# A change to a kernel

A Trainium2 kernel in raw Bass. Each change is traced through the code before it is run; then its result is given, and at the end why.

## The inputs

From the reference program:

~~~python
D_MODEL = 1024
BATCH = 1
SEQ = 128
DEPTH = 2
DEC_BATCH = 1
DEC_SEQ = 512
PAST_LEN = 128
GRID_W = 64
EPS = 1e-6
Q_BLOCK = 128
ROPE_BASE = 10000.0
CHUNK = 128
SG_WIDTH = 512
SG_GROUPS = 8
SG_GROUP_DIM = SG_WIDTH // SG_GROUPS
DIFF_HEADS = 4
DIFF_HEAD_DIM = 64
DIFF_WIDTH = DIFF_HEADS * 2 * DIFF_HEAD_DIM
NA_HEADS = 8
NA_HEAD_DIM = 64
NA_WIDTH = NA_HEADS * NA_HEAD_DIM
NA_WIN_R = 8
NA_WIN_C = 16
FNET_GROUPS = 4
FNET_WIDTH = D_MODEL
FNET_GROUP_DIM = FNET_WIDTH // FNET_GROUPS
N_BRANCH = 4
IN_SIZES = (SG_WIDTH, SG_WIDTH, SG_WIDTH,
            DIFF_WIDTH, DIFF_WIDTH, DIFF_WIDTH, DIFF_WIDTH,
            NA_WIDTH, NA_WIDTH, NA_WIDTH, NA_WIDTH,
            FNET_WIDTH, N_BRANCH * D_MODEL)
IN_WIDTH = sum(IN_SIZES)
IN_SPLITS = tuple(int(v) for v in np.cumsum(IN_SIZES)[:-1])
kernel_name = "hybrid_diffusion_gated_branches_step"
~~~

The reference program's inputs, by name, type and shape:

~~~text
x_prompt: float32 [1, 128, 1024]
x_sample: float32 [1, 512, 1024]
cache_diff_k: float32 [1, 2, 128, 4, 128]
cache_diff_v: float32 [1, 2, 128, 4, 128]
cache_na_k: float32 [1, 2, 128, 8, 64]
cache_na_v: float32 [1, 2, 128, 8, 64]
c: float32 [1, 1024]
c_ctx: float32 [1024]
w_mod: float32 [2, 1024, 3072]
b_mod: float32 [2, 3072]
g_pre: float32 [2, 1024]
g_post: float32 [2, 1024]
w_in: float32 [2, 1024, 10752]
sg_norm_g: float32 [2, 512]
sg_w: float32 [2, 8, 128, 128]
sg_b: float32 [2, 8, 128]
diff_lam_q1: float32 [2, 64]
diff_lam_k1: float32 [2, 64]
diff_lam_q2: float32 [2, 64]
diff_lam_k2: float32 [2, 64]
diff_subln_g: float32 [2, 128]
na_rpb: float32 [2, 8, 15, 31]
w_proj_sg: float32 [2, 512, 1024]
w_proj_diff: float32 [2, 512, 1024]
w_proj_na: float32 [2, 512, 1024]
w_proj_fnet: float32 [2, 1024, 1024]
w_out: float32 [2, 1024, 1024]
~~~

## The kernel

This version passes the check below. Parts that the changes do not touch are left out, as marked.

~~~python
from contextlib import ExitStack
import concourse.bass as bass
from concourse import mybir
F32 = mybir.dt.float32
F32R = mybir.dt.float32r
ALU = mybir.AluOpType
ACT = mybir.ActivationFunctionType
AX_X = mybir.AxisListType.X
P = 128
D_MODEL = 1024
DEPTH = 2
SEQ = 128
DEC = 512
NTOK = DEC + SEQ
TILES = NTOK // P
KT = D_MODEL // P
HALF = NTOK // 2
DH = 64
EPS = 1e-6
SLOT = 1024
# ... lines 21 to 37 left out
SIGNALS = {
    ("XS",): {"xss": 1},
    ("Xa",): {"epsd": 1, "powd": 1},
    ("Xb",): {"xn": 1},
    ("MOD",): {"chain": 2},
    ("DK", 0): {"moddot": 2, "modk": 2},
# ... lines 44 to 56 stand in the diff
    ("LSG",): {"load": 48},
    ("VS",): {"xss": 1, "epsd": 1, "powd": 1},
    ("VN",): {"tfree": 1},
    ("F", "sgg"): {"dready": 1, "free": 1, "tanhd": 1},
    ("F", "sgu"): {"dready": 1, "free": 1},
    ("SG",): {"acthi": 1, "actlo": 1, "dready": 1, "free": 1, "zfull": 1},
    ("LAT",): {"load": 64},
# ... lines 64 to 76 stand in the diff
    ("T", "dv", 2): {"used": 1},
    ("QT", "dk", True): {"qtfree": 1, "qtready": 1, "store": 16},
    ("T", "dv", 3): {"tfree": 5, "tready": 5},
    ("VO",): {"store": 16},
    ("S", "diff", False, 0): {"expd": 1, "nmax": 1, "sready": 1},
# ... lines 82 to 139 left out
def interleave(units, fillers):
    out, put, at, places = [], 0, 0, units.count(None)
# ... lines 142 to 194 left out
def layer_middle(l):
    T = lambda name: [("T", name, p) for p in range(4)]
    s = []
    dm = iter([("DM", n) for n in range(DEFERRED)] if l == 0 else [])
    some = lambda n: [d for _, d in zip(range(n), dm)]
    for f in range(4):
# ... lines 201 to 209 stand in the diff
    rest = interleave(differential(), parts([("F", "dgate", f) for f in range(4)] + branch(0)))
# ... lines 211 to 224 stand in the diff
    last = branch(2)
    for c in range(2):
# ... lines 227 to 235 left out
    s += [("MX", k) for k in range(6, KT)] + [("FENCE",), ("LEND",)]
    return s + T("wo0")
def plan():
    out = []
# ... lines 240 to 256 stand in the diff
                add(l, ("T", "sgv", 3, j))
            add(l, ("VS", j))
            if j:
                add(l, ("VN", j - 1))
        add(l, ("VN", TILES - 1), *layer_middle(l))
# ... lines 262 to 276 stand in the diff
def variant(step):
    k = step[0]
# ... lines 279 to 309 left out
class Plan:
    def __init__(self):
        self.seq = plan()
        self.steps = [s for _, s in self.seq]
        self.layer = [l for l, _ in self.seq]
        self.at = {(l, s): i for i, (l, s) in enumerate(self.seq)}
# ... lines 316 to 319 left out
        self.first_of_slot, self.last_of_slot = {}, {}
        chunk = {}
        for i, (l, step) in enumerate(self.seq):
# ... lines 323 to 345 left out
            elif i in self.slot:
                self.last_of_slot[self.slot[i]] = i
# ... lines 348 to 358 stand in the diff
        for n in range(slot):
            while waiting and waiting[0][0] <= n:
                self.stream.append(waiting.pop(0)[1])
            self.stream.append(("W", n))
# ... lines 363 to 368 left out
        self.unit = {(s[0], s[1], s[2]): s for s in self.steps if s[0] in ("S", "TP", "PV")}
        self.before, total = [], {}
# ... lines 371 to 378 left out
        step = self.steps[i]
# ... lines 380 to 391 left out
PLAN = Plan()
# ... lines 393 to 400 left out
class Count:
    def __init__(self):
        self.i, self.mine, self.passed = 0, {}, {}
    def at(self, i):
        self.i, self.mine = i, {}
    def own(self, name):
        self.mine[name] = self.mine.get(name, 0) + 1
        return PLAN.before[self.i].get(name, 0) + self.mine[name]
    def before(self, name):
        return PLAN.before[self.i].get(name, 0)
    def step(self, name, step=None, k=None, layer=None):
        layer = PLAN.layer[self.i] if layer is None else layer
        i = self.i if step is None else PLAN.at[layer, step]
        return PLAN.before[i].get(name, 0) + (PLAN.signals(i).get(name, 0) if k is None else k)
# ... lines 415 to 420 left out
def program(nc, A, O):
    with ExitStack() as ctx:
# ... lines 423 to 458 left out
        stats = sb("stats", [P, 4, 2, 8])
# ... lines 460 to 465 left out
        R1 = overlay(8704, [("X", [P, TILES, D_MODEL])],
                     [("vn", [P, TILES, 512]), ("wsT", [P, 8, P]), ("bsb", [P, 4, P]), ("gvb", [P, 512]),
                      ("sgate", [P, 2, NTOK])],
                     [("QT", [P, 4, NTOK]), ("KTt", [P, 4, NTOK]), ("cK", [P, 4, P]), ("V", [P, TILES, 512]),
                      ("cV", [P, 512])],
                     [("tabs", [P, TABS["width"]]), ("AB", [P, 3, GROUPS, 257]), ("ABn", [P, GROUPS, P + 1]),
# ... lines 472 to 478 stand in the diff
                     [("xres", [P, TILES, D_MODEL]), ("junk", [P, D_MODEL]), ("hz", [P, D_MODEL])])
        X, vn, wsT, bsb, gvb, sgate = (R1[n] for n in ("X", "vn", "wsT", "bsb", "gvb", "sgate"))
# ... lines 481 to 487 stand in the diff
        flat = mixed[:].rearrange("p k t -> p (k t)")
        rows = flat[:, 2 * SLOT:4 * SLOT].rearrange("p (c k) -> p c k", c=2)
# ... lines 490 to 495 left out
        def held(layer):
            return bufs[layer % 2], bufs[1 - layer % 2]
        veps, rstd = stats[:, 0, 0, :], stats[:, 0, 1, :]
        XST, VST, YST = 1, 2, 3
        both = diag[:].rearrange("p k c -> p (k c)")
        less, more = both[:, 0:FOLDED], both[:, 512:512 + FOLDED]
        def tab(name, rows=P):
# ... lines 503 to 509 left out
        ps = ctx.enter_context(nc.psum_tensor("ps", [P, 8, 512], F32))
        sems = {n: ctx.enter_context(nc.semaphore(n)) for n in SEMS}
# ... lines 512 to 521 left out
            return ap.rearrange("p (b r a) -> p r b a", r=8, a=8)
        def by_rows(ap):
            return ap.rearrange("p (r b a) -> p r b a", b=8, a=8)
# ... lines 525 to 530 stand in the diff
                sp.dma_start(X[:, j, :], A["x_sample"][j * P:(j + 1) * P, :] if j < 4 else A["x_prompt"]).then_inc(sems[f"xload{j}"], 16)
            count = Count()
            def load_entry(e):
                if e >= RAWS:
                    kind, n = PLAN.stream[e - RAWS]
                    if kind == "W":
                        sp.wait_ge(sems["lo"], n + 1)
                    else:
                        sp.wait_ge(sems["dmod"], 2 * (n + 1))
                sp.dma_start(raw[:, e % RAWS, :], A["wstream"][e]).then_inc(sems[f"raw{e % RAWS}"], 16)
            for j in range(4, 4 + len(FIRST)):
                sp.dma_start(staged(j), A["w_mod"][:, j, :]).then_inc(sems[f"wm{j - 4}"], 16)
# ... lines 543 to 554 left out
        def _(pool):
# ... lines 556 to 565 left out
                pool.tensor_tensor(out, src, neghalf[:, 0:out.shape[-1]], ALU.pow).then_inc(sems["powd"], 1)
                pool.wait_ge(sems["powd"], count.own("powd"))
# ... lines 568 to 572 left out
            for i, (layer, step) in enumerate(PLAN.seq):
# ... lines 574 to 583 left out
                    pool.wait_ge(sems["xss"], count.step("xss"))
                    root(VST, j, ss[:, 1, j:j + 1], 512)
                elif kind == "Ya":
# ... lines 587 to 598 stand in the diff
            for name, n in count.phase(PLAN.last):
                pool.wait_ge(sems[name], n)
        @block.scalar
# ... lines 602 to 618 stand in the diff
                    e = PLAN.entry["W", s]
                    act_e.wait_ge(sems[f"raw{e % RAWS}"], 16 * (e // RAWS + 1))
# ... lines 621 to 623 left out
                    act_e.activation(whi[:, s % SPLITS, :], raw[:, e % RAWS, :], ACT.Copy).then_inc(sems["hi"], 1)
# ... lines 625 to 627 left out
                def operand_hi(kt, src, dst, scale=1.0):
                    act_e.activation(dst[:, 0, kt, :], src, ACT.Copy, scale=scale).then_inc(sems["acthi"], 1)
# ... lines 630 to 633 left out
                for i, (layer, step) in enumerate(PLAN.seq):
# ... lines 635 to 637 left out
                    hT, act = held(layer)
# ... lines 639 to 643 left out
                    elif kind == "XS":
                        j = step[1]
                        if layer == 0:
                            act_e.wait_ge(sems[f"xload{j}"], 16)
# ... lines 648 to 658 stand in the diff
                        tok = slice(j * P, (j + 1) * P)
# ... lines 660 to 666 stand in the diff
                                                   bias=modv[:, k, c:c + 1], scale=amul[:, k, c:c + 1])
                        ins.then_inc(sems["hfree"], 1)
                        act_e.wait_ge(sems["hfree"], count.own("hfree"))
                        act_e.wait_ge(sems["hfreed"], count.step("hfreed"))
                        act_e.activation(hT[:, 0, :, tok], h3, ACT.Copy).then_inc(sems["hhi"], 1)
                        act_e.wait_ge(sems["hhi"], count.own("hhi"))
                    elif kind == "HK":
                        k = step[1]
# ... lines 675 to 681 stand in the diff
                                             scale=amul[:, k, c:c + 1]).then_inc(sems["hfree"], 1)
                            act_e.wait_ge(sems["hfree"], count.own("hfree"))
                        act_e.activation(hT[:, 0, k, :], h[:, 0:NTOK], ACT.Copy).then_inc(sems["hhi"], 1)
                        act_e.wait_ge(sems["hhi"], count.own("hhi"))
# ... lines 686 to 689 left out
                    elif kind == "LSG":
                        act_e.wait_ge(sems["htp"], count.before("htp"))
                        if layer:
                            act_e.wait_ge(sems["store"], count.before("store"))
# ... lines 694 to 705 left out
                    elif kind == "LFN":
                        load(tabs[:], A["dft"])
                    elif kind == "VS":
                        j = step[1]
# ... lines 710 to 715 stand in the diff
                        act_e.activation(dst[:, :, j * P:(j + 1) * P],
                                         ps[:, 6 + j % 2, :].rearrange("p (h t) -> p h t", h=4), ACT.Copy,
                                         scale=0.125 if step[1] == "dq" else 1.0).then_inc(sems["qtfree"], 1)
# ... lines 719 to 721 left out
                    elif kind == "VO":
                        if step[1] == "nv":
                            act_e.wait_ge(sems[PLAN.free(layer, ("VT", 3))], count.step(PLAN.free(layer, ("VT", 3)), ("VT", 3)))
                        load(O["new_diff_v" if step[1] == "dv" else "new_na_v"][layer], V[:, 4, :], "store")
                    elif kind == "KO":
                        act_e.wait_ge(sems["qtready"], count.step("qtready"))
                        act_e.activation(nko[:], ps[:, 6, :], ACT.Copy).then_inc(sems["kout"], 1)
                        act_e.wait_ge(sems["kout"], count.own("kout"))
                        load(O["new_na_k"][layer], nko[:], "store")
                    elif kind == "F":
                        name, f = step[1], step[2]
                        act_e.wait_ge(sems["dready"], count.step("dready"))
                        if name in ("nq", "nk", "nv"):
                            dst = {"nq": QT, "nk": KTt, "nv": G}[name]
                            scale = 0.125 if name == "nq" else 1.0
# ... lines 737 to 744 left out
                            act_e.activation(dst[:, f, DEC:NTOK], ps[:, 2 * b + 1, DEC - HALF:HALF], ACT.Copy,
                                             scale=scale).then_inc(sems[f"free{b}"], 1)
# ... lines 747 to 770 left out
                            act_e.wait_ge(sems["chain"], count.step("chain", ("FB", g - 1), 2))
# ... lines 772 to 836 left out
                            act_e.wait_ge(sems["tready"], count.step("tready", k=j + 1))
# ... lines 838 to 840 left out
                        act_e.wait_ge(sems["tready"], count.step("tready"))
# ... lines 842 to 849 left out
        def _(dve):
# ... lines 851 to 857 left out
            dve.scalar_tensor_tensor(rows, rows_t, 1.0, rows, ALU.add, ALU.mult).then_inc(sems["rows"], 1)
            dve.wait_ge(sems["rows"], 1)
            dve.wait_ge(sems["early"], 32)
            dve.tensor_scalar(bmod1[:], bmod[:, 0, KT:2 * KT], 1.0, None, ALU.add).then_inc(sems["rows"], 1)
            dve.wait_ge(sems["rows"], 2)
# ... lines 863 to 867 left out
            if True:
# ... lines 869 to 873 left out
                for i, (layer, step) in enumerate(PLAN.seq):
# ... lines 875 to 877 left out
                    hT, act = held(layer)
# ... lines 879 to 883 left out
                        dve.wait_ge(sems["hfree"], count.before("hfree"))
                        dve.tensor_tensor(modv[:, 0:2 * KT, :], mod3, bmod[:, layer, 0:2 * KT].unsqueeze(2).to_broadcast([P, 2 * KT, 2]),
                                          ALU.add).then_inc(sems["chain"], 1)
                        dve.wait_ge(sems["chain"], count.own("chain"))
                        dve.scalar_tensor_tensor(amul[:], modv[:, KT:2 * KT, :], 1.0,
                                                 gpre[:, layer, :].unsqueeze(2).to_broadcast([P, KT, 2]), ALU.add, ALU.mult).then_inc(sems["chain"], 1)
                        dve.wait_ge(sems["chain"], count.own("chain"))
# ... lines 891 to 893 left out
                                          bmod[:, layer, 2 * KT:3 * KT].unsqueeze(2).to_broadcast([P, KT, 2]), ALU.add).then_inc(sems["chain"], 1)
                        dve.wait_ge(sems["chain"], count.own("chain"))
                        dve.tensor_tensor(ggate[:], modv[:, 2 * KT:3 * KT, :],
                                          gpost[:, layer, :].unsqueeze(2).to_broadcast([P, KT, 2]), ALU.mult).then_inc(sems["chain"], 1)
                        dve.wait_ge(sems["chain"], count.own("chain"))
# ... lines 899 to 933 left out
                            dve.tensor_tensor(lam[:, l, 6:7], lam[:, l, 1:2], lam[:, l, 0:1], ALU.subtract).then_inc(sems["chain"], 1)
                            dve.wait_ge(sems["chain"], count.own("chain"))
                            dve.tensor_tensor(lam[:, l, 6:7], lam[:, l, 6:7], lam[:, l, 4:5], ALU.subtract).then_inc(sems["chain"], 1)
                            dve.wait_ge(sems["chain"], count.own("chain"))
                            dve.tensor_scalar(subln[:, l:l + 1], subln[:, l:l + 1], lam[:, l, 5:6], 0.5, ALU.mult, ALU.mult).then_inc(sems["chain"], 1)
                            dve.wait_ge(sems["chain"], count.own("chain"))
                    elif kind == "Xa":
                        j = step[1]
                        dve.wait_ge(sems["xss"], count.step("xss", ("XS", j)))
                        dve.tensor_scalar(stats[:, XST, 0, j:j + 1], ss[:, 0, j:j + 1], 1.0 / D_MODEL, EPS, ALU.mult, ALU.add).then_inc(sems["epsd"], 1)
                        dve.wait_ge(sems["epsd"], count.own("epsd"))
                    elif kind == "Ya":
# ... lines 946 to 948 left out
                        dve.tensor_scalar(stats[:, YST, 0, j:j + 1], ss[:, 2, j:j + 1], 1.0 / D_MODEL, EPS, ALU.mult, ALU.add).then_inc(sems["epsd"], 1)
                        dve.wait_ge(sems["epsd"], count.own("epsd"))
                    elif kind == "H":
                        j = step[1]
                        c = int(j == TILES - 1)
                        tok = slice(j * P, (j + 1) * P)
                        h3 = hz[j % 2].rearrange("p (k t) -> p k t", k=KT)
                        dve.wait_ge(sems["htp"], count.step("htp"))
                        for k in range(4, KT):
                            ins = dve.tensor_scalar(h3[:, k, :], ps[:, 5 + (2 * j + 1) % 3, (k - 4) * P:(k - 3) * P],
# ... lines 959 to 968 stand in the diff
                        dve.wait_ge(sems["xn"], count.own("xn"))
                    elif kind == "VN":
                        j = step[1]
                        dve.wait_ge(sems["load"], count.step("load", ("LSG",)))
                        dve.wait_ge(sems["powd"], count.step("powd", ("VS", j)))
                        dve.scalar_tensor_tensor(vn[:, j, :], ps[:, j, :], stats[:, VST, 1, j:j + 1], gvb[:],
                                                 ALU.mult, ALU.mult).then_inc(sems["tfree"], 1)
                        dve.wait_ge(sems["tfree"], count.own("tfree"))
                    elif kind == "T" and step[:3] == ("T", "wo1", 3):
# ... lines 978 to 980 left out
                        dve.tensor_tensor(X[:, j, 512:1024], ps[:, j, :], grow[:, c, 512:1024], ALU.mult).then_inc(sems["tfree"], 1)
                        dve.wait_ge(sems["tfree"], count.own("tfree"))
                    elif kind == "T" and step[2] == 3 and len(step) == 3:
                        name = step[1]
# ... lines 985 to 992 stand in the diff
                            elif name == "wo0":
                                c = int(j == TILES - 1)
                                dve.wait_ge(sems["xss"], count.step("xss", k=j + 1))
                                dve.tensor_tensor(X[:, j, 0:512], src, grow[:, c, 0:512], ALU.mult).then_inc(sems["tfree"], 1)
                                dve.wait_ge(sems["tfree"], count.own("tfree"))
                            else:
# ... lines 999 to 1006 stand in the diff
                                dve.tensor_tensor(rt[:, 0, :].rearrange("p (g c) -> p g c", g=8), v8,
                                                  ropeC[:, j, :].unsqueeze(1).to_broadcast([P, 8, DH]), ALU.mult).then_inc(sems["chain"], 1)
                                dve.wait_ge(sems["chain"], count.own("chain"))
                                s5 = src.rearrange(grp, g=8, a=2, b=2)
                                r5 = rt[:, 1, :].rearrange(grp, g=8, a=2, b=2)
                                t4 = ropeS[:, j, :].rearrange("p (a b i) -> p a b i", a=2, b=2)
                                for h in range(2):
# ... lines 1014 to 1025 stand in the diff
                        name, f = step[1], step[2]
                        if name in ("dgate", "ngate", "sgg", "fgate"):
                            dst = {"sgg": sgate[:, f % 2, :], "fgate": fgate[:, f % 2, :]}.get(name, G[:, f % 4, :])
# ... lines 1029 to 1083 left out
                                                         esum[:, slot:slot + 1], ALU.mult, ALU.mult).then_inc(sems["chain"], 1)
                                dve.wait_ge(sems["chain"], count.own("chain"))
# ... lines 1086 to 1099 left out
                            dve.tensor_scalar(yb[:, f % 2, t, :], out_pv, rsum[:, r:r + 1], None, ALU.mult).then_inc(sems["pvfree"], 1)
                            dve.wait_ge(sems["pvfree"], count.own("pvfree"))
                        else:
                            dve.tensor_scalar(yb[:, f % 2, t, hh * 64:hh * 64 + 64], ps[:, 6 + u % 2, SPAN:SPAN + 64],
                                              rsum[:, r:r + 1], 0.5, ALU.mult, ALU.mult).then_inc(sems["pvfree"], 1)
                            dve.wait_ge(sems["pvfree"], count.own("pvfree"))
# ... lines 1106 to 1110 left out
                            dve.tensor_scalar(z3, y3, SHRINK, CLAMP, ALU.mult, ALU.min).then_inc(sems["chain"], 1)
                            dve.wait_ge(sems["chain"], count.own("chain"))
                            dve.tensor_scalar(z3, z3, -CLAMP, None, ALU.max).then_inc(sems["chain"], 1)
                            dve.wait_ge(sems["chain"], count.own("chain"))
                            dve.tensor_tensor(z[:], z[:], z[:], ALU.mult).then_inc(sems["chain"], 1)
                            dve.wait_ge(sems["chain"], count.own("chain"))
                        elif part == 1:
                            dve.tensor_reduce(ss[:, 0, 0:TILES], z3, AX_X, ALU.add).then_inc(sems["chain"], 1)
                            dve.wait_ge(sems["chain"], count.own("chain"))
                            dve.tensor_scalar(finite[:, 0:TILES], ss[:, 0, 0:TILES], OVERFLOW, None, ALU.is_lt).then_inc(sems["chain"], 1)
                            dve.wait_ge(sems["chain"], count.own("chain"))
                            dve.tensor_scalar(ss[:, 0, 0:TILES], ss[:, 0, 0:TILES], OVERFLOW, 1.0 / (SHRINK * SHRINK * P),
                                              ALU.min, ALU.mult).then_inc(sems["chain"], 1)
                            dve.wait_ge(sems["chain"], count.own("chain"))
# ... lines 1125 to 1127 left out
                            dve.wait_ge(sems["powd"], count.step("powd", ("NR", "diff", f, 1)))
                            dve.tensor_tensor(rstd[:, 0:TILES], rstd[:, 0:TILES], finite[:, 0:TILES], ALU.mult).then_inc(sems["chain"], 1)
# ... lines 1130 to 1134 left out
                    elif kind == "YT":
                        gate, kt = G[:, step[2], :], step[2] + (4 if step[1] == "diff" else 0)
# ... lines 1137 to 1180 left out
                    elif kind == "FB":
# ... lines 1182 to 1187 left out
                        for half in range(2):
# ... lines 1189 to 1206 left out
                            kt = 2 * g + half
# ... lines 1208 to 1247 left out
        def _(pe):
# ... lines 1249 to 1259 left out
            if True:
# ... lines 1261 to 1265 left out
                for i, (layer, step) in enumerate(PLAN.seq):
# ... lines 1267 to 1269 left out
                    hT, act = held(layer)
# ... lines 1271 to 1279 left out
                    if kind == "H":
                        j = step[1]
                        pe.wait_ge(sems["xn"], count.step("xn", ("Xb", j)))
                        for a in range(2):
# ... lines 1284 to 1286 left out
                            for k in range(4):
                                at = (4 * a + k) * P
                                ins = pe.transpose(ps[:, 5 + (2 * j + a) % 3, k * P:(k + 1) * P], normed(layer, j)[:, at:at + P], ident[:])
                            ins.then_inc(sems["htp"], 1)
                    elif kind == "HK":
                        k = step[1]
                        if k == 0:
                            pe.wait_ge(sems["xn"], count.step("xn", ("Xb", TILES - 1)))
                            pe.wait_ge(sems["modk"], count.step("modk", ("DK", 0)))
                        if k >= 2:
                            pe.wait_ge(sems["hfree"], count.step("hfree", ("HK", k - 2)))
                        for j in range(TILES):
                            if j == 4 and k:
                                pe.wait_ge(sems["hfree"], count.step("hfree", ("HK", k - 1), 1))
                            ins = pe.transpose(ps[:, 7, 0:P] if j == 4 else ps[:, 5 + k % 2, j * P:(j + 1) * P],
                                               X[:, j, k * P:(k + 1) * P], ident[:])
                            if j >= 3:
# ... lines 1304 to 1310 stand in the diff
                            ins = three(ps[:, j, :], hT[:, 0, kt, tok], hT[:, 1, kt, tok], hi[:, cols], lo[:, cols], kt == 0, kt == KT - 1)
                            if kt == KT - 1:
                                ins.then_inc(sems["tready"], 1)
                        if kt % 2 and kt < KT - 1:
                            ins.then_inc(sems["used"], 1)
# ... lines 1316 to 1322 stand in the diff
                            pe.wait_ge(sems["tfree"], count.step("tfree", ("T", "wo0", 3), j + 1))
                        for k in range(2):
                            kt, tok = 2 * part + k, slice(j * P, (j + 1) * P)
                            cols = slice(k * 512, (k + 1) * 512)
                            ins = three(ps[:, j, :], hT[:, 0, kt, tok], hT[:, 1, kt, tok], hi[:, cols], lo[:, cols],
                                        kt == 0, kt == KT - 1)
                        if part == 3:
                            ins.then_inc(sems["tready"], 1)
                        elif j == TILES - 1:
                            ins.then_inc(sems["used"], 1)
                    elif kind == "T":
                        part = step[2]
                        for j in range(TILES):
                            if part == 0:
                                if j in (0, 2) and count.before(f"free{j // 2}"):
                                    pe.wait_ge(sems[f"free{j // 2}"], count.before(f"free{j // 2}"))
# ... lines 1339 to 1344 left out
                            for k in range(2):
                                kt = 2 * part + k
                                tok = slice(j * P, (j + 1) * P)
# ... lines 1348 to 1354 left out
                    elif kind in ("F", "M", "P", "PART"):
                        whole = step[1] if kind == "PART" else step
                        small = whole[0] == "P" and whole[1] < 3
                        src, base, at, ks = (act if whole[0] == "P" else hT), 0, 0, KT
                        if small:
                            base, at, ks = 4 * (whole[1] % 2), 4 * (whole[2] % 2), 4
# ... lines 1361 to 1453 left out
                    elif kind == "PV":
# ... lines 1455 to 1458 left out
                        if name == "na" and t == 4 and hh == 0:
                            pe.wait_ge(sems[PLAN.free(layer, ("VT", f))], count.step(PLAN.free(layer, ("VT", f)), ("VT", f)))
# ... lines 1461 to 1474 left out
                    elif kind == "YT":
                        f = step[2]
# ... lines 1477 to 1483 stand in the diff
                            if step[1] == "na" and t == 3:
                                ins = pe.transpose(dflat(b, DEC).rearrange("p (b c) -> p b c", b=8)[:, 7::-7, :], src, ident[:])
                            else:
                                ins = pe.transpose(dflat(b)[:, at:at + P], src, ident[:])
                        ins.then_inc(sems["dready"], 1)
                    elif kind == "FA":
                        pe.wait_ge(sems["fold"], count.step("fold", ("FD", GROUPS - 1)))
                        for j, at in enumerate((0, P, DEC)):
                            if j < 2:
                                pe.wait_ge(sems[f"free{j}"], count.before(f"free{j}"))
                            else:
                                pe.wait_ge(sems["expd"], count.before("expd"))
# ... lines 1496 to 1587 left out
def weight_stream(np, x):
    w_in, w_out = x["w_in"], x["w_out"]
    proj = [x["w_proj_sg"], x["w_proj_diff"], x["w_proj_na"], x["w_proj_fnet"]]
    rows = lambda a: a.reshape(-1, P, a.shape[-1])
# ... lines 1592 to 1617 left out
def kernel(**inputs):
# ... lines 1619 to 1653 left out
    A = {k: nc.dram_tensor(f"in_{k}", arrays[f"in_{k}"].shape, F32, kind="ExternalInput").ap() for k in a}
# ... lines 1655 to 1663 left out
~~~

## The check

Each version is built for the chip and then run in the instruction-level simulator with its race detector on. The run must end, and the outputs must be finite and agree with the reference within bounds. A version can fail by a data race, a semaphore race, a deadlock, NaN or inf, wrong values, a read of memory that it has not written, or a refusal by the build. The simulator fills memory that was never written with NaN and refuses most reads of bytes that still belong to an earlier tile. The race detector takes semaphore waits and drains, with what follows from them, as order. Queue order serves between TensorE's matmuls and transposes, except in the row-tile case below; on another engine it does not order a compute instruction's write after an earlier compute instruction's read, whatever the distance. It also counts as data races, when nothing orders them, two engines on one PSUM bank and 32-partition quadrant, reads included; two matmuls from different row tiles of one tiling mode into one bank and quadrant; and two Pool instructions in which different Q7 cores both read or both write the same 16 partitions, the cores being counted from each operand's start partition. A wait on an engine's compute instruction covers its earlier compute instructions. Most reads of SBUF or PSUM bytes last written under another tensor's name are refused, padding included.

## Change 1, to the kernel above

~~~diff
--- before.py
+++ after.py
@@ -44,13 +44,14 @@
     ("DK", 1): {"moddot": 2, "modk": 1},
     ("DK", 4): {"moddot": 4, "modk": 2},
     ("LAM",): {"lamdot": 2 * DEPTH, "lamexp": 1, "chain": 3 * DEPTH},
-    ("HK",): {"htp": 2, "hfree": 2, "hhi": 1, "hlo": 1},
+    ("HK",): {"htp": 2, "hfree": 2, "hhi": 1},
+    ("HL",): {"hlo": 1},
     ("TK", 0): {},
     ("TK", 1): {"used": 1},
     ("TK", 7): {"tready": 5},
     ("MODG",): {"chain": 2},
     ("DM",): {"dmod": 2},
-    ("H",): {"htp": 2, "hfree": 1, "hfreed": 1, "hhi": 1, "hlo": 1},
+    ("H",): {"htp": 2, "hfree": 1, "hfreed": 1, "hhi": 1},
     ("T", "sgv", 0): {},
     ("T", "sgv", 0, 4): {"used": 1},
     ("T", "sgv", 3): {"tready": 1},
@@ -64,13 +65,13 @@
     ("T", "dq", 0): {"used": 1},
     ("T", "dq", 1): {"used": 1},
     ("T", "dq", 2): {"used": 1},
-    ("T", "dq", 3): {"chain": 8, "rope": 4, "tfree": 5, "tready": 5},
+    ("T", "dq", 3): {"chain": 12, "rope": 4, "tfree": 5, "tready": 5},
     ("T", "dk", 0): {"used": 1},
     ("QT", "dq", False): {"qtfree": 1, "qtready": 1},
     ("T", "dk", 1): {"used": 1},
     ("T", "dk", 2): {"used": 1},
     ("QT", "dq", True): {"qtfree": 1, "qtready": 1},
-    ("T", "dk", 3): {"chain": 8, "rope": 4, "tfree": 5, "tready": 5},
+    ("T", "dk", 3): {"chain": 12, "rope": 4, "tfree": 5, "tready": 5},
     ("T", "dv", 0): {"used": 1},
     ("QT", "dk", False): {"qtfree": 1, "qtready": 1},
     ("T", "dv", 1): {"used": 1},
@@ -201,9 +202,10 @@
         s += [("F", "sgg", f)] + some(1) + [("F", "sgu", f), ("SG", f)] + some(1)
     s += [("FENCE",), ("LAT",)]
     for t in T("dq"):
-        s += [t] + (some(1) if t[2] < 3 else [])
+        s += [t] + (some(2) if t[2] < 3 else [])
     tk, tv = T("dk"), T("dv")
-    s += [tk[0], ("QT", "dq", 0), ("QT", "dq", 1), tk[1], ("QT", "dq", 2), ("QT", "dq", 3), tk[2], ("QT", "dq", 4), tk[3]]
+    s += [tk[0], ("QT", "dq", 0), ("QT", "dq", 1), tk[1], ("QT", "dq", 2), ("QT", "dq", 3)] + some(1) + [tk[2], ("QT", "dq", 4)]
+    s += some(1) + [tk[3]]
     s += [tv[0], ("QT", "dk", 0), ("QT", "dk", 1)] + some(1) + [tv[1], ("QT", "dk", 2), ("QT", "dk", 3)] + some(1)
     s += [tv[2], ("QT", "dk", 4)] + some(1) + [tv[3]]
     s += [("FENCE",), ("VO", "dv")]
@@ -211,14 +213,14 @@
     before = rest.index(("P", 0, 2))
     for n, step in enumerate(rest):
         s.append(step)
-        if step[0] == "S" and n < before:
+        if step[0] == "S" and step[6] and n < before:
             s += some(1)
     assert not some(1)
-    s += [("FENCE",), ("LNA",), ("E", 0), ("F", "nq", 0), ("F", "nk", 0), ("F", "nv", 0), ("VT", 0)]
+    s += [("FENCE",), ("LNA",), ("E", 0), ("F", "nq", 0), ("F", "nv", 0), ("F", "nk", 0), ("VT", 0)]
     between = []
     for f in range(4):
         if f < 3:
-            between += [("F", n, f + 1) for n in ("nq", "nk", "nv")] + [("VT", f + 1)]
+            between += [("F", n, f + 1) for n in ("nq", "nv", "nk")] + [("VT", f + 1)]
         between += [("F", "ngate", f)]
     s += interleave(neighbourhood(), parts(between + branch(1))) + [("VO", "nv"), ("KO",)]
     s += [("FENCE",), ("LFN",), ("MODG",)]
@@ -240,17 +242,22 @@
     def add(l, *steps):
         if l < DEPTH:
             out.extend((l, s) for s in steps)
-    for j in range(TILES):
-        add(0, ("XS", j), ("Xa", j), ("Xb", j))
+    add(0, *[("XS", j) for j in range(TILES)], ("ZC",), ("Xa", 0))
+    for j in range(1, TILES):
+        add(0, ("Xa", j), ("Xb", j - 1))
+    add(0, ("Xb", TILES - 1))
     for k in range(KT):
         add(0, ("DK", k), ("HK", k))
+        if k:
+            add(0, ("HL", k - 1))
         if k >= 2:
             add(0, ("TK", k - 2))
+    add(0, ("HL", KT - 1))
     add(0, ("LSG",), ("LAM",), ("TK", KT - 2), ("TK", KT - 1))
     V = lambda *pj: [("T", "sgv", p, j) for p, j in pj]
     for l in range(DEPTH):
         if l:
-            add(l, *V((0, 0), (0, 1), (1, 0), (1, 1)), ("H", 3), *V((0, 2), (1, 2), (2, 0), (2, 1), (2, 2)), ("H", 4), ("LSG",),
+            add(l, *V((0, 0), (0, 1), (1, 0), (1, 1)), ("H", 3), ("HL", 3), *V((0, 2), (1, 2), (2, 0), (2, 1), (2, 2)), ("H", 4), ("HL", 4), ("LSG",),
                 *V((0, 3), (1, 3), (2, 3), (0, 4), (1, 4), (2, 4)))
         for j in range(TILES):
             if l:
@@ -262,15 +269,17 @@
         add(l + 1, ("MOD",))
         for j in range(TILES):
             add(l, *[("T", "wo1", p, j) for p in range(4)])
-            if j >= 2:
-                add(l + 1, ("H", j - 2))
             add(l, ("Ya", j))
             if j:
                 add(l + 1, ("Xa", j - 1))
+            if j >= 2:
+                add(l + 1, ("H", j - 2))
             add(l, ("Yb", j))
-            add(l + 1, ("XS", j))
             if j:
                 add(l + 1, ("Xb", j - 1))
+            if j >= 2:
+                add(l + 1, ("HL", j - 2))
+            add(l + 1, ("XS", j))
         add(l + 1, ("Xa", TILES - 1), ("Xb", TILES - 1))
     add(0, ("FENCE",))
     return out
@@ -348,11 +357,13 @@
         self.slots = slot
         self.last = len(self.steps) - 1
         self.issue = {}
-        start = self.at[0, ("HK", 0)]
+        start = floor = self.at[0, ("HK", 0)]
         for n in range(slot):
             i = max(self.first_of_slot[n - AHEAD] if n >= AHEAD else start,
                     self.last_of_slot[n - SPLITS] + 1 if n >= SPLITS else start)
-            self.issue.setdefault(i, []).append(n)
+            if self.layer[self.first_of_slot[n]] and self.steps[self.first_of_slot[n]] == ("T", "sgv", 3, 0):
+                floor = self.at[1, ("T", "sgv", 0, 2)]
+            self.issue.setdefault(max(i, floor), []).append(n)
         self.stream, self.entry = [], {}
         waiting = [(sum(first < i for first in self.first_of_slot.values()) + LEAD, ("D", s[1]))
                    for i, s in enumerate(self.steps) if s[0] == "DM"]
@@ -472,7 +483,7 @@
                       ("grow", [P, 2, D_MODEL]), ("Vs", [P, FOLDED])])
         R2 = overlay(7680, [("stage2", [P, 6, SLOT]), ("gap", [P, 1024]), ("lamv", [P, DEPTH, 4, DH])],
                      [("G", [P, 4, NTOK]), ("Pm", [P, 4, NTOK]), ("AT", [P, 2, NTOK]), ("yb", [P, 2, TILES, P])],
-                     [("gpad", [P, 4, NTOK]), ("qr", [P, TILES, 512]), ("rt", [P, 2, 512]), ("ropeC", [P, 4, DH]),
+                     [("plain", [P, 4, 512]), ("gpad", [P, 512]), ("qr", [P, TILES, 512]), ("rt", [P, 2, 512]), ("ropeC", [P, 4, DH]),
                       ("ropeS", [P, 4, DH]), ],
                      [("gpad2", [P, 4, NTOK]), ("nko", [P, 512])],
                      [("EO", [P, GROUPS, 2, NTOK]), ("fgate", [P, 2, NTOK]), ("diag", [P, KT, P])],
@@ -481,7 +492,7 @@
         QT, KTt, cK, V, cV = (R1[n] for n in ("QT", "KTt", "cK", "V", "cV"))
         tabs, AB, ABn, Vs = (R1[n] for n in ("tabs", "AB", "ABn", "Vs"))
         stage2, lamv, G, Pm, AT, yb, qr, rt = (R2[n] for n in ("stage2", "lamv", "G", "Pm", "AT", "yb", "qr", "rt"))
-        ropeC, ropeS, nko, EO, fgate = (R2[n] for n in ("ropeC", "ropeS", "nko", "EO", "fgate"))
+        plain, ropeC, ropeS, nko, EO, fgate = (R2[n] for n in ("plain", "ropeC", "ropeS", "nko", "EO", "fgate"))
         grow, xres, diag, junk = R1["grow"], R2["xres"], R2["diag"], R2["junk"]
         spare = gate_m[:].rearrange("p a t -> p (a t)")[:, 0:SLOT]
         hz = (R2["hz"][:], spare)
@@ -525,6 +536,8 @@
         block = ctx.enter_context(nc.Block())
         @block.sync
         def _(sp):
+            for c, n in enumerate(("c_row", "ctx_row")):
+                sp.dma_start(rows[:, c, :], A[n].partition_broadcast(P)).then_inc(sems["crow"], 16)
             for j in range(4):
                 sp.dma_start(staged(j), A["w_mod"][:, j, :]).then_inc(sems["wm12"], 16)
             for j in range(TILES):
@@ -587,12 +600,6 @@
                     j = step[1]
                     pool.wait_ge(sems["epsd"], count.step("epsd"))
                     power(stats[:, YST, 1, j:j + 1], stats[:, YST, 0, j:j + 1])
-                elif kind == "HK":
-                    k = step[1]
-                    hT = held(layer)[0]
-                    pool.wait_ge(sems["hhi"], count.step("hhi"))
-                    pool.tensor_tensor(hT[:, 1, k, :], hz[k % 2][:, 0:NTOK], hT[:, 0, k, :].bitcast(F32), ALU.subtract).then_inc(sems["hlo"], 1)
-                    pool.wait_ge(sems["hlo"], count.own("hlo"))
                 elif kind == "NR" and step[3] == 1:
                     pool.wait_ge(sems["epsd"], count.step("epsd"))
                     power(rstd[:, 0:TILES], veps[:, 0:TILES])
@@ -602,17 +609,12 @@
         def _(act_e):
             act_e.dma_start(cond[:], A["cond"]).then_inc(sems["first"], 16)
             act_e.dma_start(ident[:], A["ident"]).then_inc(sems["first"], 16)
-            for c, n in enumerate(("c_row", "ctx_row")):
-                act_e.dma_start(rows[:, c, :], A[n].partition_broadcast(P)).then_inc(sems["crow"], 16)
             for dst, src in ((bmod[:], A["b_mod"]), (gpre[:], A["g_pre"])):
                 act_e.dma_start(dst, src).then_inc(sems["early"], 16)
             act_e.wait_ge(sems["first"], 32)
             act_e.activation(silc[:], cond[:], ACT.Tanh, scale=0.5).then_inc(sems["tanhc"], 1)
             act_e.wait_ge(sems["crow"], 32)
             act_e.activation(rows_t, rows, ACT.Tanh, scale=0.5).then_inc(sems["tanhc"], 1)
-            act_e.wait_ge(sems["modrow"], 1)
-            act_e.activation(z[0:2, 0:512], ps[0:2, 7, :], ACT.Copy).then_inc(sems["modcopied"], 1)
-            act_e.wait_ge(sems["modcopied"], 1)
             if True:
                 count = Count()
                 def high(s):
@@ -648,11 +650,10 @@
                         else:
                             act_e.wait_ge(sems["yout"], count.step("yout", ("Yb", j), layer=layer - 1))
                         squares(X[:, j, :], spare if layer == 0 else junk[:], ss[:, 0, j:j + 1])
-                    elif kind == "Xb" and layer == 0:
-                        j = step[1]
-                        act_e.wait_ge(sems["powd"], count.step("powd", ("Xa", j)))
-                        act_e.activation(X[:, j, :], X[:, j, :], ACT.Copy, scale=stats[:, XST, 1, j:j + 1]).then_inc(sems["xn"], 1)
-                        act_e.wait_ge(sems["xn"], count.own("xn"))
+                    elif kind == "ZC":
+                        act_e.wait_ge(sems["modrow"], 1)
+                        act_e.activation(z[0:2, 0:512], ps[0:2, 7, :], ACT.Copy).then_inc(sems["modcopied"], 1)
+                        act_e.wait_ge(sems["modcopied"], 1)
                     elif kind == "H":
                         j = step[1]
                         c = int(j == TILES - 1)
@@ -660,7 +661,7 @@
                         h3 = hz[j % 2].rearrange("p (k t) -> p k t", k=KT)
                         act_e.wait_ge(sems["chain"], count.step("chain", ("MOD",)))
                         if j >= 2:
-                            act_e.wait_ge(sems["hlo"], count.step("hlo", ("H", j - 2)))
+                            act_e.wait_ge(sems["hlo"], count.step("hlo", ("HL", j - 2)))
                         act_e.wait_ge(sems["htp"], count.step("htp", k=1))
                         for k in range(4):
                             ins = act_e.activation(h3[:, k, :], ps[:, 5 + 2 * j % 3, k * P:(k + 1) * P], ACT.Identity,
@@ -675,7 +676,7 @@
                         h = hz[k % 2]
                         act_e.wait_ge(sems["modk"], count.step("modk", ("DK", k)))
                         if k >= 2:
-                            act_e.wait_ge(sems["hlo"], count.step("hlo", ("HK", k - 2)))
+                            act_e.wait_ge(sems["hlo"], count.step("hlo", ("HL", k - 2)))
                         act_e.wait_ge(sems["htp"], count.step("htp"))
                         for c, src, at, n in ((1, ps[:, 7, 0:P], DEC, P), (0, ps[:, 5 + k % 2, :], 0, DEC)):
                             act_e.activation(h[:, at:at + n], src, ACT.Identity, bias=modv[:, k, c:c + 1],
@@ -710,6 +711,16 @@
                         act_e.wait_ge(sems["tready"], count.step("tready", ("T", "sgv", 3, j)) if layer else
                                       count.step("tready", ("TK", KT - 1), j + 1))
                         squares(ps[:, j, :], junk[:, 0:512], ss[:, 1, j:j + 1])
+                    elif kind == "T" and step[1] in ("dq", "dk") and step[2] == 3:
+                        for j in range(TILES):
+                            if step[1] == "dk":
+                                if j < 4:
+                                    act_e.wait_ge(sems["rope"], count.step("rope", ("T", "dq", 3), j + 1))
+                                else:
+                                    act_e.wait_ge(sems["qtready"], count.step("qtready", ("QT", "dq", j)))
+                            act_e.wait_ge(sems["tready"], count.step("tready", k=j + 1))
+                            act_e.activation(plain[:, j, :] if j < 4 else qr[:, 4, :], ps[:, j, :], ACT.Copy).then_inc(sems["tfree"], 1)
+                            act_e.wait_ge(sems["tfree"], count.own("tfree"))
                     elif kind == "QT":
                         dst, j = (QT, KTt)[step[1] == "dk"], step[2]
                         act_e.wait_ge(sems["qtready"], count.step("qtready"))
@@ -959,10 +970,19 @@
                                                     amul[:, k, c:c + 1], modv[:, k, c:c + 1], ALU.mult, ALU.add)
                         ins.then_inc(sems["hfreed"], 1)
                         dve.wait_ge(sems["hfreed"], count.own("hfreed"))
-                        dve.wait_ge(sems["hhi"], count.step("hhi"))
+                    elif kind == "HL" and layer:
+                        j = step[1]
+                        tok = slice(j * P, (j + 1) * P)
+                        h3 = hz[j % 2].rearrange("p (k t) -> p k t", k=KT)
+                        dve.wait_ge(sems["hhi"], count.step("hhi", ("H", j)))
                         dve.tensor_tensor(hT[:, 1, :, tok], h3, hT[:, 0, :, tok].bitcast(F32), ALU.subtract).then_inc(sems["hlo"], 1)
                         dve.wait_ge(sems["hlo"], count.own("hlo"))
-                    elif kind == "Xb" and layer:
+                    elif kind == "HL":
+                        k = step[1]
+                        dve.wait_ge(sems["hhi"], count.step("hhi", ("HK", k)))
+                        dve.tensor_tensor(hT[:, 1, k, :], hz[k % 2][:, 0:NTOK], hT[:, 0, k, :].bitcast(F32), ALU.subtract).then_inc(sems["hlo"], 1)
+                        dve.wait_ge(sems["hlo"], count.own("hlo"))
+                    elif kind == "Xb":
                         j = step[1]
                         dve.wait_ge(sems["powd"], count.step("powd", ("Xa", j)))
                         dve.tensor_scalar(normed(layer, j), X[:, j, :], stats[:, XST, 1, j:j + 1], None, ALU.mult).then_inc(sems["xn"], 1)
@@ -985,8 +1005,12 @@
                         if name == "dq":
                             dve.wait_ge(sems["load"], count.step("load", ("LAT",)))
                         for j in range(TILES):
-                            dve.wait_ge(sems["tready"], count.step("tready", k=j + 1))
-                            src = ps[:, j, :]
+                            if name in ("dq", "dk"):
+                                dve.wait_ge(sems["tfree"], count.step("tfree", k=j + 1))
+                                src = plain[:, min(j, 3), :]
+                            else:
+                                dve.wait_ge(sems["tready"], count.step("tready", k=j + 1))
+                                src = ps[:, j, :]
                             if name == "dv":
                                 dve.tensor_copy(V[:, j, :], src).then_inc(sems["tfree"], 1)
                                 dve.wait_ge(sems["tfree"], count.own("tfree"))
@@ -999,8 +1023,6 @@
                                 if name == "dk":
                                     dve.wait_ge(sems["qtready"], count.step("qtready", ("QT", "dq", j)))
                                 if j == 4:
-                                    dve.tensor_copy(qr[:, 4, :], src).then_inc(sems["tfree"], 1)
-                                    dve.wait_ge(sems["tfree"], count.own("tfree"))
                                     continue
                                 grp = "p (g a b i) -> p g a b i"
                                 v8 = src.rearrange("p (g c) -> p g c", g=8)
@@ -1014,12 +1036,8 @@
                                     ins = dve.tensor_tensor(r5[:, :, :, h, :], s5[:, :, :, 1 - h, :],
                                                             t4[:, :, h, :].unsqueeze(1).to_broadcast([P, 8, 2, 16]),
                                                             ALU.mult)
-                                    if h:
-                                        ins.then_inc(sems["tfree"], 1)
-                                        dve.wait_ge(sems["tfree"], count.own("tfree"))
-                                    else:
-                                        ins.then_inc(sems["chain"], 1)
-                                        dve.wait_ge(sems["chain"], count.own("chain"))
+                                    ins.then_inc(sems["chain"], 1)
+                                    dve.wait_ge(sems["chain"], count.own("chain"))
                                 dve.tensor_tensor(qr[:, j, :], rt[:, 0, :], rt[:, 1, :], ALU.add).then_inc(sems["rope"], 1)
                                 dve.wait_ge(sems["rope"], count.own("rope"))
                     elif kind == "F":
@@ -1304,7 +1322,7 @@
                                 ins.then_inc(sems["htp"], 1)
                     elif kind == "TK":
                         kt = step[1]
-                        pe.wait_ge(sems["hlo"], count.step("hlo", ("HK", kt)))
+                        pe.wait_ge(sems["hlo"], count.step("hlo", ("HL", kt)))
                         for j in range(TILES):
                             tok = slice(j * P, (j + 1) * P)
                             cols = slice(kt % 2 * 512, kt % 2 * 512 + 512)
@@ -1316,7 +1334,7 @@
                     elif kind == "T" and len(step) == 4:
                         _, name, part, j = step
                         if name == "sgv":
-                            pe.wait_ge(sems["hlo"], count.step("hlo", ("H", j)))
+                            pe.wait_ge(sems["hlo"], count.step("hlo", ("HL", j)))
                             if part == 0:
                                 pe.wait_ge(sems["tfree"], count.step("tfree", ("T", "wo1", 3, j), layer=layer - 1))
                         elif part == 0:
@@ -1477,7 +1495,7 @@
                         if step[1] == "diff":
                             pe.wait_ge(sems["nrm"], count.step("nrm", ("NR", "diff", f, 2)))
                         else:
-                            pe.wait_ge(sems["pvfree"], count.before("pvfree"))
+                            pe.wait_ge(sems["pvfree"], count.step("pvfree", PLAN.unit["PV", "na", 10 * f + 9]))
                         for t in range(TILES):
                             at = t * P + 64 if step[1] == "na" and t < 4 else t * P
                             src = yb[:, f % 2, t, :]
~~~

### Trace

1. The diff, hunk by hunk.
- SIGNALS: `hlo` moves from `HK` and `H` to a new `HL`; `chain` goes 8 to 12 in `("T","dq",3)` and `("T","dk",3)`.
- `layer_middle`: some `DM` steps move earlier, `S` fillers gain a `step[6]` test, and `nv` now precedes `nk`.
- `plan`: all `XS` first, then new `ZC`, then `Xa`/`Xb` skewed; `HL` steps added; `H`, `Xb`, `XS` reordered at the layer boundary.
- `issue`: a `floor` delays some layer-1 splits.
- R2: `plain [P,4,512]` is added and `gpad` shrinks to `[P,512]`.
- Queues: the `crow` DMAs move from ACT to SP; Pool loses `HK`; the ACT copy into `z` becomes `ZC`; layer-0 `Xb` moves from ACT to DVE.
- ACT copies the dq/dk banks 0-4 into `plain` or `qr[:,4,:]`; DVE reads `plain`.
- `HL` runs on DVE; PE waits name `HL`; `YT` waits for one `PV` unit.

2. Signal counts. For j 0..3 DVE does `rt[:,0]` (1 chain) and h = 0, 1 (2 chain): 3 × 4 = 12, as declared. `rope` is 4. `tfree` is 5, all on ACT now. `HL` does one `hlo` in each layer branch. `HK` keeps htp 2, hfree 2, hhi 1. Every count agrees with its code.

3. `ZC` has no SIGNALS row. Is that a failed lookup? Its `modcopied` is waited at the literal 1, so it needs no count. The lookup method is left out. Between `("SG",)` and `("LAT",)` the printed table has no `FENCE` row, though the plan puts one there, which suggests a default, without proving it.

4. Space in R2. Old: gpad 4 × 640 = 2560 words. New: 2048 + 512 = 2560. `qr`, `rt`, `ropeC` and `ropeS` keep their offsets; no growth.

5. `plain`, first writer and reader. ACT: `act_e.activation(plain[:, j, :] if j < 4 else qr[:, 4, :], ps[:, j, :], ACT.Copy).then_inc(sems["tfree"], 1)`. DVE waits `count.step("tfree", k=j + 1)` and then reads `plain[:, min(j, 3), :]`. j = 0 waits base+1; j = 3 waits base+4. At j = 4 DVE waits base+5 and continues without reading. All bytes are written under `plain` first. ACT reading fp32 PSUM and writing SBUF is legal by the Trainium skill's PSUM page. The `("FENCE",), ("LAT",)` pair stands before dq, so the earlier R2 users close there; the fence's body is left out.

6. Reuse by dk. Can ACT overwrite `plain[:,0]` while DVE still reads it for dq? ACT waits `rope` of dq at j+1. DVE increments `rope` only after waiting its three chain increments, which finish all reads of `plain[:,j]`. For j = 4, ACT waits `qtready` of `("QT","dq",4)`, PE's read of `qr[:,4]`. PE's order is tk[2], QT dq 4, tk[3], so this wait is met before the PE matmuls of tk[3] matter; no cycle.

7. Two producers of `tfree`: could DVE's dv increments satisfy an ACT dk wait? DVE waits all five dk counts, j = 4 included, before it enters dv. VN's DVE increments precede dq by the fence. Each threshold therefore has one possible producer, and no semaphore race arises.

8. DVE neighbours in rope: `rt[:,0]` for j+1 follows the `rope` own-wait, so the reading add has completed. Both h instructions now wait `chain`. `G`, overlapping `plain`, is written by DVE for dgate after those waits.

9. `HL` in layer 0. Order: DK0 HK0 DK1 HK1 HL0 DK2 HK2 HL1 TK0, to HK7 HL6 TK5 HL7. HL0 waits hhi = 1; ACT HK2 waits HL0 before rewriting `hz[0]`; TK0 waits HL0. Last: TK7 waits HL7, placed before LSG. Engine-attached increments fire on completion (the Trainium skill's PSUM page), so the reads of `hz` are done. The Pool block lost only its own waits.

10. `HL` in layer 1. At j = 2: Ya2, Xa1, H0, Yb2, Xb1, HL0, XS2. H0 needs Xb0, done at j = 1. H2 at j = 4 has ACT wait HL0 before `hz[0]`; DVE's own HL0 wait precedes its H2 writes. H3/HL3 and H4/HL4 sit together later. `sgv` part 0 at tile 2 waits HL2, emitted in trip 4. Xa(j-1) needs XS(j-1), which ended trip j-1. Nothing waits on a later step.

11. Layer-0 `Xb` on DVE. Could it write X while ACT's `squares` reads it? powd follows epsd, which follows DVE's wait on `xss`; the chain is transitive. PE HK0 waits xn of tile 4. The target is `normed(layer, j)`, whose body is left out; HK reads `X[:, j, ...]`, so layer 0 depends on it naming X. The `layer` argument fits that reading, but no printed line settles it.

12. `ZC` after five `XS`. These need only `xload`, issued by SP without waits on ACT. `modrow` comes from PE. So `modcopied` is late but reachable. SP's `crow` loads keep their increments of 16, and ACT still waits 32.

13. `floor`. The slot first used at `("T","sgv",3,0)` is issued at `("T","sgv",0,2)`, earlier in layer 1; `max` keeps issue order rising. With slots used later than the floor, no issue falls after its use.

14. `DM` moves: up to two in a row, so two D entries sit together in the raw ring. RAWS, LEAD and AHEAD are left out, as are DEFERRED and the `S` tuple, which `assert not some(1)` depends on. No printed line contradicts them.

15. `YT` na: u = 10f+9 is the last of 5 tiles × 2 heads for group f if units run f-major, which `10 * f + 9` implies. DVE increments `pvfree` in step order, so that count covers every `yb[:, f%2]` write of the group.

16. `nv` before `nk`: VT reads `G`, now finished earlier than before. The wait of `S` on `nk` is left out, a remaining doubt.

17. Weighing: the riskiest new access is ACT's dk write to `plain`, closed by the `rope` wait; next is `normed` in layer 0, unprinted. No printed line gives a fault, so the forecast is a pass.

Verdict before the run: it passes the check (chance of passing: 75 in 100).

### Result

The version passed the check. It also gave the right result on a Trainium2 chip.

## Why change 1 passed

A near version deadlocked:

~~~text
DeadlockException: Deadlock detected!
simulate(): machine quiescent with 15 timeline(s) still parked — deadlock:
  Core 0: ACT waits for an instruction of its own.
  Core 0: ACT is stuck at I-3318 (EventSemaphore, just before kernel.py:668): hi (Sem102) is 116 and must be >= 117. ACT I-3330 (Activation, kernel.py:627) would add 1, but comes 9 instructions after this wait, on the same engine; 107 more instructions would add to it.
  Core 0: DVE is stuck at I-7160 (TensorTensor, kernel.py:979): hhi (Sem137) is 11 and must be >= 12. ACT I-3326 (Activation, kernel.py:673) would add 1, but comes 7 instructions after I-3318, where ACT is stuck; 1 more instruction would add to it.
[cut]
~~~

From that version to this one:

~~~diff
--- before.py
+++ after.py
@@ -358,12 +358,11 @@
         self.last = len(self.steps) - 1
         self.issue = {}
-        start = self.at[0, ("HK", 0)]
+        start = floor = self.at[0, ("HK", 0)]
         for n in range(slot):
-            if self.layer[self.first_of_slot[n]] and self.steps[self.first_of_slot[n]] == ("T", "sgv", 3, 0):
-                self.issue.setdefault(self.at[1, ("T", "sgv", 0, 2)], []).append(n)
-                continue
             i = max(self.first_of_slot[n - AHEAD] if n >= AHEAD else start,
                     self.last_of_slot[n - SPLITS] + 1 if n >= SPLITS else start)
-            self.issue.setdefault(i, []).append(n)
+            if self.layer[self.first_of_slot[n]] and self.steps[self.first_of_slot[n]] == ("T", "sgv", 3, 0):
+                floor = self.at[1, ("T", "sgv", 0, 2)]
+            self.issue.setdefault(max(i, floor), []).append(n)
         self.stream, self.entry = [], {}
         waiting = [(sum(first < i for first in self.first_of_slot.values()) + LEAD, ("D", s[1]))
~~~

The change could most easily have broken in the order of the weight splits. `high(s)` runs on ACT and each call adds one to `hi`, so a threshold that counts splits holds only if they are issued in the order of n.

The near version put the slot first used by `("T", "sgv", 3, 0)` at the step `("T", "sgv", 0, 2)` and then did `continue`. Later slots kept their own `i`, which could be earlier, so one could overtake it.

The message fits. ACT stops with `hi` at 116 at a wait for 117, and the next increment, I-3330, comes 9 instructions later on ACT itself. DVE wants `hhi` at 12 and finds 11: eight from `HK` plus three from `("H", 0)` to `("H", 2)`. So ACT likely stopped just ahead of `("H", 3)`, which the plan puts before `("T", "sgv", 0, 2)`. The line of the wait for 117 and the slot that set it are not printed.

Here `floor` is raised at that slot and `self.issue.setdefault(max(i, floor), []).append(n)` applies it to every later n, so none can be issued at an earlier step. The rule, from the message, is that an engine cannot pass a wait whose increment stands later in its own queue.

The trace in hindsight. Step 13 decided it: "`max` keeps issue order rising" is the right closure, but it never names `hi` or the wait that an overtaken split would strand. Its "is issued at" is right here: the step is `max(i, floor)`, which comes to `("T", "sgv", 0, 2)`, though `AHEAD` is left out.

One sentence is false as written: step 9 ends with "The Pool block lost only its own waits", but the diff also takes away Pool's subtraction that raised `hlo`, which `HL` now does on DVE; the conclusion of the step stands. The counts hold on recount: `chain` 12, `tfree` 5, and 2560 words in R2 for `plain` and `gpad` together.

Left-out lines or guesses carried steps 3 (signal lookup), 5 (fence body), 11 (`normed`), 12 (`modrow` from PE), 14 (ring constants), 15 (f-major units) and 16 (wait on `nk`). The pass settles for the simulator that these broke nothing there, and the chip gave the right result. Step 17 ranked the `rope` wait as riskiest; the near run points to split order.

To carry over. When a change delays one item of a stream whose completions are counted on one semaphore, check that every later item is delayed with it, so that no wait on the same engine stands ahead of the increment it needs.
